# A change to a kernel

A Trainium2 kernel in raw Bass. Each change is traced through the code before it is run; then its result is given, and at the end why.

## The inputs

From the reference program:

~~~python
D_MODEL = 1024
BATCH = 1
SEQ = 512
DEPTH = 4
N_MIXERS = 3
N_MLA_LAYERS = (DEPTH + 2) // 3
N_SWA_LAYERS = (DEPTH + 1) // 3
N_FOX_LAYERS = DEPTH // 3
BLOCK = 128
NEG_INF = -1e30
RMS_EPS = 1e-6
LN_EPS = 1e-5
DEEPNORM_ALPHA = (2 * DEPTH) ** 0.25
DEEPNORM_BETA = (8 * DEPTH) ** -0.25
MLA_HEADS = 16
MLA_NOPE_DIM = 64
MLA_ROPE_DIM = 32
MLA_V_DIM = 64
MLA_Q_RANK = 384
MLA_KV_RANK = 256
ROPE_THETA = 10000.0
MLA_WIDTH = MLA_HEADS * MLA_V_DIM
MLA_IN = MLA_Q_RANK + MLA_KV_RANK + MLA_ROPE_DIM + MLA_WIDTH
SWA_Q_HEADS = 16
SWA_KV_HEADS = 4
SWA_GROUP = SWA_Q_HEADS // SWA_KV_HEADS
SWA_HEAD_DIM = 64
WINDOW = 128
SWA_WIDTH = SWA_Q_HEADS * SWA_HEAD_DIM
SWA_KV_WIDTH = SWA_KV_HEADS * SWA_HEAD_DIM
SWA_IN = 2 * SWA_WIDTH + 2 * SWA_KV_WIDTH
FOX_HEADS = 16
FOX_HEAD_DIM = 64
FOX_WIDTH = FOX_HEADS * FOX_HEAD_DIM
FOX_IN = 4 * FOX_WIDTH + FOX_HEADS
DEPTH_2 = 1
HEAD_DIM = 64
MIX_WIDTH = D_MODEL
GROUP_WIDTH = MIX_WIDTH // 4
CONV_WIDTH = 3
IDX_HEADS = 8
def setup_inputs(seed=0):
    out = dict(first_inputs(seed))
    for name, value in second_inputs(seed + 1).items():
        if name != "x":
            out[name + "_2"] = value
    return out
def setup_inputs(seed=0):
    import zlib
    import numpy as np
    out = dict(_drawn_inputs(seed))
    spreads = {}
    factors = {'mla_q_norm': 8.0, 'mla_kv_norm': 8.0, 'swa_sinks': 7.72, 'g_ple_2': 23.548}
    for name, (base, spread) in spreads.items():
        noise = np.random.default_rng([zlib.crc32(name.encode()), seed]).standard_normal(out[name].shape)
        drawn = base * np.exp(spread * noise) if base else spread * noise
        out[name] = jnp.asarray(drawn.astype(out[name].dtype))
    for name, factor in factors.items():
        out[name] = (out[name] * factor).astype(out[name].dtype)
    return out
~~~

## The kernel

This version passes the check below. Parts that the changes do not touch are left out, as marked.

~~~python
from contextlib import ExitStack
import numpy as np
import concourse.bass as bass
from concourse import mybir
F32 = mybir.dt.float32
F32R = mybir.dt.float32r
I32 = mybir.dt.int32
ALU = mybir.AluOpType
ACT = mybir.ActivationFunctionType
P = 128
S = 512
T = S // P
D = 1024
KD = D // P
# ... lines 15 to 28 left out
D_FF = 2816
KF = D_FF // P
KF_A = 16
# ... lines 32 to 37 left out
RING = 4
RAW = 3
LEAD = 3
UNIT = 1024
CAUSAL_KEYS = [128, 256, 384, 512]
WINDOW_KEYS = [128, 256, 256, 256]
VF_PARTS = [(0, 3), (3, 6), (6, 8)]
# ... lines 45 to 50 stand in the diff
def plan_units(w):
    units = []
    def tile(name, src, c0, n=P):
        units.append((name, KD, n, [(None, 0, n, reads(src, c0, c0 + n))], 0))
    def values(src, c0):
        for half in range(2):
            units.append(("v", KD // 2, 256, [(None, 0, 256, reads(src[half * 512:(half + 1) * 512, :], c0, c0 + 256))], 0))
    def rows(name, src, n, first=0):
        for k in range(first, first + n):
            units.append((name, 1, D, [(0, 0, D, src[k * P:(k + 1) * P, :])], 0))
    def mla(j):
# ... lines 62 to 99 left out
        rows("out", w["mla_w_out"][j], KD)
    mla(0)
# ... lines 102 to 110 stand in the diff
        tile("gate", swa, D + 512 + i * P)
    rows("out", w["swa_w_out"][0], KD)
    fox = w["fox_w_in"][0]
    for k0, k1 in VF_PARTS:
        units.append(("vf", k1 - k0, 256 + HEADS, [(None, 0, 256, reads(fox[k0 * P:k1 * P, :], 2 * D, 2 * D + 256)),
# ... lines 116 to 131 left out
    cq, iq, ik, iw, dq = 1024, 1792, 2304, 2368, 2376
# ... lines 133 to 136 left out
        tile("iq", w_in, iq + i * P)
    for c in range(2):
        for part in range(3):
# ... lines 140 to 155 left out
    for lo, hi in ((0, KF_A), (KF_A, KF)):
        for m in range(lo, hi):
            tile("ff_gate", w["w_gate_up_2"][0], m * P)
            tile("ff_up", w["w_gate_up_2"][0], D_FF + m * P)
# ... lines 160 to 163 left out
def build(nc, w, consts, out):
    units = plan_units(w)
    ctx = ExitStack()
    with ctx:
# ... lines 168 to 172 left out
        OTh, OTl = sb("OTh", [P, KD, S], F32R), sb("OTl", [P, KD, S], F32R)
        QKh, QKl = sb("QKh", [P, 8, S], F32R), sb("QKl", [P, 8, S], F32R)
        AB = sb("AB", [P, 8192])
        x_tok = AB[:, 0:T * D].rearrange("p (t n) -> p t n", t=T)
        V = sb("V", [P, T, 256])
        VV = [V, sb("V_odd", [P, T, 256])]
        G = sb("G", [P, 8, S])
        PB = AB[:, T * D:8192]
# ... lines 181 to 205 left out
        banks = ctx.enter_context(nc.psum_tensor("banks", [P, 8, S], F32))
        bank = [banks[:, i, :] for i in range(8)]
# ... lines 208 to 214 left out
        vec = [PB[:, 0:1024], PB[:, 1024:2048]]
        YT = PB[:, 2048:3072]
        HT = [YT, PB[:, 3072:4096]]
# ... lines 218 to 224 left out
        grp = sem("grp")
        bank_free = [sem("bank_free0"), sem("bank_free1")]
        g_hi = sem("g_hi")
# ... lines 228 to 235 left out
        y_done = sem("y_done")
        y_sum = sem("y_sum")
        y3 = sem("y3")
        x_new = sem("x_new")
        dev_done = sem("dev_done")
        src_done = sem("src_done")
        xt_done = sem("xt_done")
        xt_hi, xt_lo = sem("xt_hi"), sem("xt_lo")
# ... lines 244 to 247 left out
        win_in, tri_in, pool_in, p_in, rel_in, onehot_in, rel_dma = (
            sem(n) for n in ("win_in", "tri_in", "pool_in", "p_in", "rel_in", "onehot_in", "rel_dma"))
# ... lines 250 to 291 left out
        place = {}
        slot_at, raw_at, fix_at, n_fix = [0] * RAW, [], [], 0
        for u, unit in enumerate(units):
# ... lines 295 to 298 left out
        def view(t, u, ring):
            _, nk, ncol, _, _ = units[u]
# ... lines 301 to 385 left out
        def _(pe):
# ... lines 387 to 391 left out
            def unit(name):
                assert units[c.u][0] == name, (name, units[c.u][0])
                pe.wait_ge(lo_done, c.u + 1)
                h, l = view(w_hi, c.u, RING), view(w_lo, c.u, RING)
                c.u += 1
                return h, l
# ... lines 398 to 413 left out
            opened = []
            def columns(part, lo, hi, first, last):
                h, l, o, n0 = part
                nk, m = h.shape[1], h.shape[2]
                for k in range(nk):
                    mm = three(o[0:m, lo - n0:hi - n0], h[:, k, :], l[:, k, :], XTh[:, k, lo:hi], XTl[:, k, lo:hi],
                               first and k == 0, last and k == nk - 1)
                    if last and k < nk - 1:
                        weave()
                return mm
            def tile(name, n0=0):
                if opened:
                    part, done = opened.pop(0)
                    assert part[3] == n0
                    mm = columns(part, n0, done, False, True)
                else:
                    h, l = unit(name)
                    mm = columns((h, l, begin(), n0), n0, S, True, True)
# ... lines 432 to 455 stand in the diff
                tile(name)
                for h in heads:
                    ready[c.head + h] = c.g
            def pair_values(p):
                values()
                ready_pv[c.pair + p] = c.g
            def values(head=0):
                parts = [unit("v"), unit("v")]
                for half in range(2):
                    o = begin()
                    for t in (2 * half, 2 * half + 1):
                        ts = slice(t * P, (t + 1) * P)
                        for k in range(KD):
# ... lines 469 to 475 left out
            def attention(heads, between=None):
# ... lines 477 to 493 left out
                def turn(i):
                    hd, a = heads[i], a0 + i
                    pe.wait_ge(p_done, a + 1)
                    for j in (0, 1, 3, 2):
                        if j != 3 and a:
                            pe.wait_ge(t_free, 3 * (a - 1) + j + 1)
                        for t in hd.tiles(j):
                            col = hd.at[t] + j * P - ((t + 1) * P - hd.keys[t])
                            o = (hd.pn[1] if j == 3 else 0) + (t - j) * P
                            mm = nc.tensor.transpose(bank[PT_BANK[j]][:, o:o + P], SB[a % 2][:, col:col + P], ident[:, :])
                        if j != 1:
                            mm.then_inc(t_done, 1)
# ... lines 506 to 527 left out
            def pair_attention(pairs, fill, ahead):
                a0, n_pairs = c.pair, len(pairs)
                t_first = [c.tch + 2 * len(pairs[0].t_chunks) * i for i in range(n_pairs)]
                def scores(i, ch):
# ... lines 532 to 553 left out
                    for t in pr.s_chunks[ch]:
                        ts, ks, cols = at(t)
                        if pr.aug:
                            rows, r0, _ = pr.aug
# ... lines 558 to 569 left out
                def turn(i, x, ch):
                    if i < 0 or ch >= len(pairs[i].t_chunks):
                        return
                    pr, a = pairs[i], a0 + i
                    pe.wait_ge(pnorm, 2 * a + x + 1)
                    if c.tch >= 2:
                        pe.wait_ge(pt_free, c.tch - 1)
                    o = 0
                    for j in pr.t_chunks[ch]:
                        for t in pr.tiles(j):
                            col = pr.at[t] + j * P - ((t + 1) * P - pr.keys[t])
                            mm = nc.tensor.transpose(bank[4 + c.tch % 2][:, o:o + P], SBP[a % 2][x][:, col:col + P], ident[:, :])
                            o += P
                    mm.then_inc(pt_done, 1)
                    c.tch += 1
# ... lines 585 to 640 left out
            def row_step(k, t, src, part, first, last):
                for half in range(2):
                    ah, al = src(k, slice(t * P, (t + 1) * P))
                    hs = slice(half * S, (half + 1) * S)
                    mm = three(bank[2 * t + half][:, :], ah, al, part[0][:, 0, hs], part[1][:, 0, hs], first, last)
# ... lines 646 to 651 left out
            def out_ahead(name, src, k, chunk_at=None):
                pe.wait_ge(ps_free, c.sch)
                if chunk_at:
                    groups_stored(pe, chunk_at(k))
                else:
                    pe.wait_ge(po_lo, c.pair + k + 1)
                begun.append(unit(name))
# ... lines 659 to 665 stand in the diff
                held = RING if last else 0
                for k in range(n - held):
                    ahead = k < len(begun)
                    if chunk_at:
                        groups_stored(pe, chunk_at(k))
                    elif paired:
                        pe.wait_ge(po_lo, c.pair - KD + k + 1)
                    part = begun[k] if ahead else unit(name)
                    for t in range(T):
# ... lines 675 to 680 left out
                        mm = row_step(k, t, src, part, k == 0 and (first or t == T - 1), False)
                    gone.append(mid(mm))
                if not last:
                    return
                begun.clear()
                if chunk_at:
                    groups_stored(pe, chunk_at(n - 1))
                elif paired:
# ... lines 689 to 714 stand in the diff
                    pe.wait_ge(src_done, c.src + 1)
                    c.src += 1
                else:
                    pe.wait_ge(*ready)
                for half in range(2):
                    for i in range(4):
                        ch = 4 * half + i
                        mm = nc.tensor.transpose(bank[2 * t + half][:, i * P:(i + 1) * P],
                                                 src(t)[:, ch * P:(ch + 1) * P], ident[:, :])
                    mm.then_inc(xt_done, 1)
                    c.xt += 1
            def of(*tiles):
                return lambda k, ts: (tiles[0][:, k, ts], tiles[1][:, k, ts])
            def mla(j):
# ... lines 729 to 817 left out
                        query(i + 3)
# ... lines 819 to 833 stand in the diff
            pe.wait_ge(pool_cst, 2)
            for n in range(2):
# ... lines 836 to 847 stand in the diff
                elif pos == 2 and -1 <= i < 7:
                    tile("gate")
            pair_attention(swa_pairs(), fill, lambda k: out_ahead("out", of(OTh, OTl), k))
            vf = []
            def value_part(o, t, n):
                ts = slice(t * P, (t + 1) * P)
                k0, k1 = VF_PARTS[n]
                for k in range(k0, k1):
                    mm = three(o[:, 0:256 + HEADS], XTh[:, k, ts], XTl[:, k, ts], vf[n][0][:, k - k0, :], vf[n][1][:, k - k0, :],
                               k == 0, k == KD - 1)
                return mm
            def value_rows(t, at):
                place[c.g] = at
                o = begin()
# ... lines 862 to 871 stand in the diff
                    for x in range(2):
# ... lines 873 to 879 stand in the diff
            released()
            ready_pv[c.pair] = c.g
            def fill(i, pos):
# ... lines 883 to 902 left out
                    tile("gate")
# ... lines 904 to 923 stand in the diff
                keys = CAUSAL_KEYS[t]
# ... lines 925 to 929 left out
                for half in range(2):
                    for p, (qp, kp) in enumerate(((QKh, QKh), (QKh, QKl), (QKl, QKh))):
# ... lines 932 to 962 left out
            def src(k, ts):
                return OTh[:, OUT_ORDER[k], ts], OTl[:, OUT_ORDER[k], ts]
            def chunk_at(k):
# ... lines 966 to 989 stand in the diff
            for cc in range(2):
                place[c.g] = cc
                o = begin()
                pe.wait_ge(p_in, 16)
# ... lines 994 to 1001 stand in the diff
                gone.append(mid(row_step(k, ROWS[3], src, ple[k], k == 0, False)))
            for k in range(4, KD - 2):
                part = unit("ple_gate")
                for t in range(T):
                    mm = row_step(k, t, src, part, False, False)
                gone.append(mid(mm))
            parts = []
            def project(t):
                pe.wait_ge(ple_sg, t + 1)
                for i in range(2):
                    mm = row_step(i, t, of(QKh, QKl), parts[2 + i], i == 0, i == 1)
                mm.then_inc(y_done, 1)
                c.tile += 1
            for t in range(T):
# ... lines 1016 to 1021 left out
                mm.then_inc(y_done, 1)
# ... lines 1023 to 1029 left out
        def _(sp):
            sp.dma_start(ident[:, :], consts["ident"]).then_inc(ident_in, 16)
            for t in range(T):
                sp.dma_start(x_tok[:, t, :], w["x"][0, t * P:(t + 1) * P, :]).then_inc(x_in[t], 16)
# ... lines 1034 to 1038 left out
            for u in range(NU):
                if u >= RAW:
                    sp.wait_ge(lo_done, u - RAW + 1)
                if u == conv0:
                    sp.wait_ge(rel_dma, 16 * 8)
                    sp.wait_ge(xt_lo, mark["mixed"])
# ... lines 1045 to 1056 left out
            for t in range(T):
                sp.wait_ge(fin, t + 1)
                sp.dma_start(out[0, t * P:(t + 1) * P, :], x_tok[:, t, :]).then_inc(out_done, 16)
            sp.wait_ge(out_done, 16 * T)
        @block.scalar
        def _(act):
# ... lines 1063 to 1072 left out
            def early():
                split(c.u + LEAD)
                c.early = True
            def advance(n=1):
                for _ in range(n):
                    if not c.early:
                        split(c.u + LEAD)
                    c.early = False
                    c.u += 1
# ... lines 1082 to 1086 left out
            def group():
                act.wait_ge(grp, c.g + 1)
                c.g += 1
                return bank[place.get(c.g - 1, PROJ + (c.g - 1) % 2)]
            def stored(ins):
                ins.then_inc(bank_free[(c.g - 1) % 2], 1)
            def hi(dst, src, scale=1.0):
                nc.scalar.activation(dst, src, ACT.Copy, scale=scale).then_inc(g_hi, 1)
                c.hi += 1
            def pair(slot):
# ... lines 1097 to 1123 left out
            def attention(heads, between=None):
# ... lines 1125 to 1136 left out
                def turned(i):
# ... lines 1138 to 1166 left out
            def pair_attention(pairs, fill):
                a0, n_pairs = c.pair, len(pairs)
                def exps(i, x):
# ... lines 1170 to 1172 left out
                    b, n0 = a % 2, 4 * x
# ... lines 1174 to 1182 left out
                def norm(i, x):
                    if not 0 <= i < n_pairs or pairs[i].gate is not None:
                        return
                    pr, b = pairs[i], (a0 + i) % 2
                    c.inv += 1
                    act.wait_ge(pinv, c.inv)
                    for t in range(T):
                        sc = pr.score(b, x, t)
                        ins = nc.scalar.activation(sc, sc, ACT.Copy, scale=ri[:, b, 4 * x + t:4 * x + t + 1])
                    ins.then_inc(pnorm, 1)
                def turned(i):
# ... lines 1194 to 1241 left out
            def spill(t):
                act.dma_start(x_spill[t], x_tok[:, t, :]).then_inc(x_out, 16)
                c.spill += 1
            def reload(src):
                if c.spill:
                    act.wait_ge(x_out, 16 * c.spill)
                for t in ROWS:
                    act.dma_start(x_tok[:, t, :], src(t)).then_inc(x_back[t], 16)
            def turned_tile(t, save=False):
                ts = slice(t * P, (t + 1) * P)
                for half in range(2):
                    act.wait_ge(xt_done, c.xt + 1)
                    c.xt += 1
                    nc.scalar.activation(XTh[:, 4 * half:4 * half + 4, ts],
                                         bank[2 * t + half][:, :].rearrange("p (k n) -> p k n", k=4), ACT.Copy)\
                        .then_inc(xt_hi, 1)
                if save:
                    spill(t)
# ... lines 1260 to 1277 left out
            def rms(src):
# ... lines 1279 to 1283 left out
            def x_squares(t):
                act.wait_ge(x_new, c.sq + 1)
                c.sq += 1
                rms(x_tok[:, t, :])
            def y_squares(t, last_saved):
                if last_saved and t == T - 1:
                    act.wait_ge(y_sum, 1)
                else:
                    act.wait_ge(y_done, c.tile + 1)
                c.tile += 1
                rms(banks[:, 2 * t:2 * t + 2, :].rearrange("p a b -> p (a b)"))
# ... lines 1295 to 1322 stand in the diff
                    act.dma_start(COS[rows, :], consts["rope"][0:ROPE, :]).then_inc(rope_in[j], 16)
                    act.dma_start(SIN[rows, :], consts["rope"][ROPE:2 * ROPE, :]).then_inc(rope_in[j], 16)
            def mla(j):
                def latent(i):
                    advance()
# ... lines 1328 to 1342 left out
                for n in range(1, 4):
                    nc.scalar.activation(QKh[ROPE * n:ROPE * n + ROPE, 7, :], QKh[0:ROPE, 7, :].bitcast(F32), ACT.Copy).then_inc(kr_done, 1)
                for i in range(5):
                    act.wait_ge(c_tmp, 5 * j + i + 1)
                    nc.scalar.activation(OTh[:, i, :], G[:, 2 + i, :], ACT.Copy).then_inc(c_hi, 1)
# ... lines 1348 to 1365 left out
                def fill(i, pos):
# ... lines 1367 to 1373 left out
                    elif i % 2 and i < 5:
                        g = (i + 3) // 2
                        if pos == 1:
                            rope(g)
                            query(i + 3)
                            if i < 0:
                                advance()
# ... lines 1381 to 1385 left out
                    elif pos == 1 and i < 7:
                        advance()
# ... lines 1388 to 1391 left out
                groups_stored(act, c.g)
# ... lines 1393 to 1399 stand in the diff
                turned_tile(t)
            for u in range(LEAD):
# ... lines 1402 to 1404 left out
            mla(0)
# ... lines 1406 to 1414 stand in the diff
                nn = 512 if n == 0 else REL_L - 512
                stored(nc.scalar.activation(REL_V[:, n * 512:n * 512 + nn], o[0:8, 0:nn], ACT.Copy, scale=1.0 / SCALE))
# ... lines 1417 to 1428 stand in the diff
                elif pos == 2 and -1 <= i < 7:
                    advance()
# ... lines 1431 to 1437 left out
            layer_tail(save=True)
            act.wait_ge(rel_dma, 16 * 8)
            act.wait_ge(xt_lo, c.xt)
# ... lines 1441 to 1461 left out
            def pair_tile(slot):
                advance()
                hi(QKh[:, slot, :], group()[:, :])
# ... lines 1465 to 1498 left out
            layer_tail(save=True)
            mla(1)
            act.wait_ge(xt_lo, c.xt)
            advance()
            o = group()
            nc.scalar.activation(IW, o[HD:HD + IDX_HEADS, :], ACT.Copy)
            for x in range(2):
                hi(QKh[HD * x:HD * x + HD, 4, :], o[0:HD, :])
            def index_query(i):
                advance()
# ... lines 1509 to 1514 stand in the diff
            c.own += 1
            act.wait_ge(own, c.own)
# ... lines 1517 to 1523 stand in the diff
                for h in range(4):
# ... lines 1525 to 1530 left out
            def pair_tile(slot):
                advance()
                hi(QKh[:, slot, :], group()[:, :])
            def pool_tile(cc):
                advance()
# ... lines 1536 to 1555 left out
            from_tmp(OTh[:, 3, :])
# ... lines 1557 to 1565 left out
            reload(lambda t: x_spill[t])
# ... lines 1567 to 1573 stand in the diff
                    stored(nc.scalar.activation(SG[m % 2], group()[:, :], ACT.Silu))
                    advance()
# ... lines 1576 to 1578 left out
                if lo == 0:
                    advance(hi_m)
                    act.wait_ge(w_mid, mark["y3"])
# ... lines 1582 to 1588 stand in the diff
            for t in range(T):
                act.wait_ge(y_done, c.tile + max(1, 2 * t))
# ... lines 1591 to 1594 left out
        def _(dve):
# ... lines 1596 to 1600 left out
            def group():
                dve.wait_ge(grp, c.g + 1)
                c.g += 1
                return bank[place.get(c.g - 1, PROJ + (c.g - 1) % 2)]
            def stored(ins):
                ins.then_inc(bank_free[(c.g - 1) % 2], 1)
            def lo(dst, src, h):
# ... lines 1608 to 1610 left out
            def pair(slot):
# ... lines 1612 to 1645 left out
            def attention(heads, between=None):
# ... lines 1647 to 1675 left out
                def norm(i):
                    hd, a = heads[i], a0 + i
                    b = a % 2
                    dve.wait_ge(exp_done, a + 1)
                    if hd.sink is not None:
                        link(nc.vector.tensor_tensor(rs[:, b, 0:4], rs[:, b, 0:4], es[:, b, 0:4], ALU.add))
                    link(nc.vector.reciprocal(ri[:, b, 0:4], rs[:, b, 0:4]))
                    for t in range(T):
                        ins = nc.vector.tensor_scalar(hd.score(b, t), hd.score(b, t), ri[:, b, t:t + 1], None, ALU.mult)
                    ins.then_inc(p_done, 1)
# ... lines 1686 to 1695 left out
                def rest(i):
# ... lines 1697 to 1701 left out
                    lo(l[rows, ch, :], src, h[rows, ch, :]).then_inc(bank_free[(g - 1) % 2], 1)
# ... lines 1703 to 1718 left out
            def pair_attention(pairs, fill):
# ... lines 1720 to 1758 left out
                def norm(i, x):
                    if not 0 <= i < n_pairs:
                        return
                    pr, a = pairs[i], a0 + i
                    b, ns = a % 2, slice(4 * x, 4 * x + 4)
                    dve.wait_ge(pexp, 2 * a + x + 1)
                    if pr.sinks is not None:
                        link(nc.vector.tensor_tensor(rs[:, b, ns], rs[:, b, ns], es[:, b, ns], ALU.add))
                    if pr.gate is None:
                        nc.vector.reciprocal(ri[:, b, ns], rs[:, b, ns]).then_inc(pinv, 1)
                        return
                    link(nc.vector.reciprocal(ri[:, b, ns], rs[:, b, ns]))
                    for t in range(T):
                        ins = nc.vector.tensor_scalar(pr.score(b, x, t), pr.score(b, x, t), ri[:, b, 4 * x + t:4 * x + t + 1],
                                                      None, ALU.mult, ALU.add, accum_out=unused[:, t:t + 1])
                    ins.then_inc(pnorm, 1)
# ... lines 1775 to 1818 left out
                c.pair += n_pairs
            def low(t):
                ts = slice(t * P, (t + 1) * P)
                for half in range(2):
                    dve.wait_ge(xt_hi, c.xt + 1)
                    c.xt += 1
# ... lines 1825 to 1842 stand in the diff
            def h_norm(n, t, gain):
                r = inverse()
                if n > 1:
                    dve.wait_ge(xt_done, xt0[0] + 2 * (n - 1))
                nc.vector.scalar_tensor_tensor(HT[t % 2], x_tok[:, t, :], r, gain, ALU.mult, ALU.mult).then_inc(src_done, 1)
            def ln_tail(i):
                xt0[0] = c.xt
                def make(n, t):
# ... lines 1851 to 1853 left out
                    dve.wait_ge(y_done, c.tile + 1)
                    c.tile += 1
                    y = y_of(t)
                    link(nc.vector.scalar_tensor_tensor(y, x_tok[:, t, :], ALPHA, y, ALU.mult, ALU.add))
# ... lines 1858 to 1860 left out
                    c.ln += 1
                    dve.wait_ge(ln_var, c.ln)
# ... lines 1863 to 1873 stand in the diff
                    if i == 0:
                        dve.wait_ge(vec_in[n], 32)
                    if n == 4:
                        dve.wait_ge(x_back[t], 16 * 5)
                    y = y_of(t)
                    c.tile += 1
                    if last_saved and t == T - 1:
                        dve.wait_ge(y_done, c.tile)
                        nc.vector.tensor_tensor(y, y, Y3, ALU.add).then_inc(y_sum, 1)
# ... lines 1883 to 1889 stand in the diff
                    c.g += 1
                    stored(nc.vector.reciprocal(DV[n], DV[n]))
                    groups_stored(dve, c.g)
                    for i in range(lo, hi):
                        nc.vector.scalar_tensor_tensor(G[:, 2 + i, :], G[:, 2 + i, :], qg[:, j, i:i + 1], DV[n],
                                                       ALU.mult, ALU.mult).then_inc(c_tmp, 1)
                def low_latent(i):
                    dve.wait_ge(c_hi, 5 * j + i + 1)
                    nc.vector.tensor_tensor(OTl[:, i, :], G[:, 2 + i, :], OTh[:, i, :].bitcast(F32), ALU.subtract).then_inc(c_lo, 1)
# ... lines 1899 to 1904 left out
                lo(QKl[0:ROPE, 7, :], RA[0:ROPE, :], QKh[0:ROPE, 7, :]).then_inc(kr_done, 1)
# ... lines 1906 to 1968 left out
            for t in range(T):
                low(t)
            dve.wait_ge(cst, N_CST)
            dve.wait_ge(ident_in, 16)
            nc.vector.tensor_scalar(nsink[:, :], sink[:, :], -1.0, None, ALU.mult)
# ... lines 1974 to 1987 stand in the diff
                    query_pair(i + 3)
# ... lines 1989 to 1993 left out
            for rows in (QKh, QKl):
# ... lines 1995 to 2007 left out
            def pair_tile(slot):
                o = group()
                stored(lo(QKl[:, slot, :], o[:, :], QKh[:, slot, :]))
# ... lines 2011 to 2041 left out
            lo(QKl[0:HD, 4, :], o[0:HD, :], QKh[0:HD, 4, :])
            stored(lo(QKl[HD:P, 4, :], o[0:HD, :], QKh[HD:P, 4, :]))
# ... lines 2044 to 2050 stand in the diff
                t, h0 = 1 + n // 2, n % 2 * 4
                for h in range(4):
# ... lines 2053 to 2104 left out
            def pair_tile(slot):
                o = group()
                stored(lo(QKl[:, slot, :], o[:, :], QKh[:, slot, :]))
# ... lines 2108 to 2149 left out
            for t in range(T):
# ... lines 2151 to 2153 left out
                dve.wait_ge(y_done, c.tile + min(2 * t + 3, 2 * T))
# ... lines 2155 to 2158 left out
                nc.vector.tensor_tensor(x_tok[:, t, :], x_tok[:, t, :], YT, ALU.add).then_inc(fin, 1)
        @block.gpsimd
        def _(pool):
# ... lines 2162 to 2168 left out
            def fix(u):
                if u < NU and units[u][4]:
                    _, nk, ncol, _, _ = units[u]
# ... lines 2172 to 2254 left out
    for group, names in ((w, {n: inputs[n] for n in _INS}), (consts, tables())):
# ... lines 2256 to 2263 left out
~~~

## The check

Each version is built for the chip and then run in the instruction-level simulator with its race detector on. The run must end, and the outputs must be finite and agree with the reference within bounds. A version can fail by a data race, a semaphore race, a deadlock, NaN or inf, wrong values, a read of memory that it has not written, or a refusal by the build. The simulator fills memory that was never written with NaN and refuses most reads of bytes that still belong to an earlier tile. The race detector takes semaphore waits and drains, with what follows from them, as order. Queue order serves between TensorE's matmuls and transposes, except in the row-tile case below; on another engine it does not order a compute instruction's write after an earlier compute instruction's read, whatever the distance. It also counts as data races, when nothing orders them, two engines on one PSUM bank and 32-partition quadrant, reads included; two matmuls from different row tiles of one tiling mode into one bank and quadrant; and two Pool instructions in which different Q7 cores both read or both write the same 16 partitions, the cores being counted from each operand's start partition. A wait on an engine's compute instruction covers its earlier compute instructions. Most reads of SBUF or PSUM bytes last written under another tensor's name are refused, padding included.

## Change 1, to the kernel above

~~~diff
--- before.py
+++ after.py
@@ -45,6 +45,7 @@
 FOX_VALUES = {-1: 1, 2: 2, 5: 3}
 OUT_ORDER = (0, 1, 2, 3, 6, 7, 4, 5)
 ROWS = (3, 2, 1, 0)
+TURNS = {"ln": {(1, 3): 0, (2, 3): 1, (3, 3): 2}, "rms": {(2, 1): 0, (3, 1): 1}, "ln_rms": {(3, 1): 0, (3, 2): 1}}
 MLA_OUT = [5, 6, 7, 3, 4, 0, 1, 2]
 def reads(src, c0, c1):
     return src[:, c0:c1].rearrange("(k p) n -> p k n", p=P)
@@ -102,9 +103,9 @@
     swa = w["swa_w_in"][0]
     for i in range(2):
         tile("k", swa, D + i * P)
+    tile("q", swa, 0)
     values(swa, D + 256)
-    for i in range(2):
-        tile("q", swa, i * P)
+    tile("q", swa, P)
     for i in range(8):
         if i + 2 < 8:
             tile("q", swa, (i + 2) * P)
@@ -432,24 +433,33 @@
                 end(mm)
                 weave()
                 released()
-            def open_half(name, n0):
+            def open_half(name, n0=0):
                 n = len(opened)
-                if n == 2:
-                    place[c.g + n] = 4
+                if n >= 2:
+                    place[c.g + n] = 2 + n
                 h, l = unit(name)
                 part = (h, l, begin(n), n0)
                 columns(part, 256, S, True, False)
                 opened.append((part, 256))
-            def halves(*batches):
-                def early(n):
-                    if n < len(batches):
-                        for name, n0 in batches[n]:
-                            open_half(name, n0)
-                    elif opened[0][0][3] < P:
-                        part = opened[0][0]
-                        columns(part, P, 256, False, False)
-                        opened[0] = (part, P)
+            def early_ln(*names):
+                def early(turn):
+                    open_half(names[0])
+                    open_half(names[1])
+                    turn(3)
+                    open_half(names[2])
                 return early
+            def early_ff(turn):
+                open_half("ff_gate")
+                turn(2)
+                open_half("ff_up")
+                open_half("ff_gate")
+                turn(3)
+            def early_mixed(turn):
+                open_half("ik")
+                for _ in range(3):
+                    open_half("iq", P)
+                turn(2)
+                turn(3)
             ready, ready_v = {}, {}
             ready_q, ready_pv, ready_rope, mixed_at = {}, {}, {}, {}
             def head_tile(name, *heads):
@@ -659,7 +669,7 @@
                 for t in range(2):
                     row_step(k, t, src, begun[k], k == 0, False)
                     weave()
-            def out_rows(name, n, src, first=True, last=True, turned=None, lag=1, chunk_at=None, early=None):
+            def out_rows(name, n, src, first=True, last=True, turned=None, turn_at=None, chunk_at=None, early=None):
                 paired = bool(begun)
                 if not begun:
                     groups_stored(pe, c.g)
@@ -689,26 +699,23 @@
                     pe.wait_ge(po_lo, c.pair)
                 parts = []
                 at0 = c.xt
+                def turn(n_row):
+                    turn_tile(ROWS[n_row], turned)
                 for n_row, t in enumerate(ROWS):
                     for i in range(held):
                         if n_row == 0:
                             parts.append(unit(name))
-                        if lag == 2 and n_row >= 2 and i == held - 1:
-                            turn_tile(ROWS[n_row - 2], turned)
                         mm = row_step(n - held + i, t, src, parts[i], False, i == held - 1)
                         if n_row == T - 1 and i < held - 1:
                             gone.append(mid(mm))
-                    mm.then_inc(y_done, 1)
-                    c.tile += 1
-                    if lag == 1 and n_row:
-                        turn_tile(ROWS[n_row - 1], turned)
+                        if i == held - 1:
+                            mm.then_inc(y_done, 1)
+                            c.tile += 1
+                        if (n_row, i) in turn_at:
+                            turn(turn_at[n_row, i])
                 gone.append((y_done, c.tile))
                 pe.wait_ge(xt_lo, at0 + 4)
-                for n_row in range(T - lag, T):
-                    early(n_row - (T - lag))
-                    turn_tile(ROWS[n_row], turned)
-                pe.wait_ge(xt_lo, at0 + 6)
-                early(lag)
+                early(turn)
                 pe.wait_ge(xt_lo, c.xt)
             def turn_tile(t, src, ready=None):
                 if ready is None:
@@ -819,15 +826,20 @@
                 def src(k, ts):
                     return OTh[:, MLA_OUT[k], ts], OTl[:, MLA_OUT[k], ts]
                 pair_attention(mla_pairs(), fill, lambda k: out_ahead("out", src, k))
-                out_rows("out", KD, src, turned=(lambda t: HT[t % 2]) if j else (lambda t: x_tok[:, t, :]), lag=2 if j else 1,
-                         early=halves((("ik", 0), ("iq", P)), (("iq", P),)) if j else halves((("k", 0), ("k", 0))))
+                out_rows("out", KD, src, turned=(lambda t: HT[t % 2]) if j else (lambda t: x_tok[:, t, :]),
+                         turn_at=TURNS["ln_rms" if j else "ln"], early=early_mixed if j else early_ln("k", "k", "q"))
             pe.wait_ge(ident_in, 16)
             for t in range(T):
                 turn_tile(t, lambda t: x_tok[:, t, :], (x_in[t], 16))
             pe.wait_ge(xt_lo, c.xt)
             mla(0)
+            def pair_tile(name, p):
+                tile(name)
+                ready_q[c.pair + p] = c.g
             for i in range(2):
                 tile("k")
+            pair_tile("q", 0)
+            place[c.g] = 5
             values()
             pe.wait_ge(onehot_in, 16)
             pe.wait_ge(cst, N_CST)
@@ -836,12 +848,8 @@
                 o = begin()
                 nn = 512 if n == 0 else REL_L - 512
                 end(nc.tensor.matmul(o[0:8, 0:nn], rel_t[:, :], REL_1H[:, n * 512:n * 512 + nn], start=True, stop=True))
-            def pair_tile(name, p):
-                tile(name)
-                ready_q[c.pair + p] = c.g
             def fill(i, pos):
                 if pos == 0 and i == -2:
-                    pair_tile("q", 0)
                     pair_tile("q", 1)
                 elif pos == 1 and -1 <= i < 5:
                     pair_tile("q", i + 3)
@@ -862,10 +870,7 @@
                 for n in range(3):
                     mm = value_part(o, t, n)
                 end(mm)
-            def vf_early(n):
-                if n:
-                    value_rows(ROWS[2], 4)
-                    return
+            def vf_early(turn):
                 o = [begin(x) for x in range(2)]
                 for m in range(3):
                     vf.append(unit("vf"))
@@ -873,7 +878,10 @@
                         mm = value_part(o[x], ROWS[x], m)
                         if m == 2:
                             end(mm)
-            out_rows("out", KD, of(OTh, OTl), turned=lambda t: x_tok[:, t, :], early=vf_early)
+                turn(3)
+                pe.wait_ge(xt_lo, c.xt - 2)
+                value_rows(ROWS[2], 4)
+            out_rows("out", KD, of(OTh, OTl), turned=lambda t: x_tok[:, t, :], turn_at=TURNS["ln"], early=vf_early)
             value_rows(ROWS[3], 5)
             released()
             released()
@@ -904,20 +912,19 @@
                 elif pos == 3 and i in FOX_VALUES:
                     pair_values(2 * FOX_VALUES[i])
             pair_attention(fox_pairs(), fill, lambda k: out_ahead("out", of(OTh, OTl), k))
-            out_rows("out", KD, of(OTh, OTl), turned=lambda t: x_tok[:, t, :], early=halves((("c", 0), ("c", 0))))
+            out_rows("out", KD, of(OTh, OTl), turned=lambda t: x_tok[:, t, :], turn_at=TURNS["ln"], early=early_ln("c", "c", "c"))
             mla(1)
             mark["mixed"] = c.xt
             tile("ik")
             at_ik = c.g
-            tile("iq", n0=P)
-            tile("iq", n0=P)
+            for _ in range(3):
+                tile("iq", n0=P)
             o = begin()
             groups_stored(pe, at_ik)
             for t in range(1, T):
                 mm = nc.tensor.transpose(o[:, IDX_HEADS * (t - 1):IDX_HEADS * t], IW[:, t * P:(t + 1) * P],
                                          ident[HD:HD + IDX_HEADS, HD:HD + IDX_HEADS])
             end(mm)
-            tile("iq", n0=P)
             tile("iq", n0=P)
             def idx_block(n):
                 t, h0 = 1 + n // 2, n % 2 * 4
@@ -966,24 +973,26 @@
                 return at_mixed if k < 4 else mixed_at[c.pair - 8 + k]
             pe.wait_ge(idx_r, 24)
             pair_attention(rel_pairs(), fill, lambda k: out_ahead("out", src, k, chunk_at))
-            out_rows("out", KD, src, turned=lambda t: HT[t % 2], lag=2, chunk_at=chunk_at,
-                     early=halves((("ff_gate", 0), ("ff_up", 0)), (("ff_gate", 0),)))
+            out_rows("out", KD, src, turned=lambda t: HT[t % 2], turn_at=TURNS["rms"], chunk_at=chunk_at, early=early_ff)
             ple = []
             def ple_step(k, t):
                 row_step(k, t, of(XTh, XTl), ple[k], k == 0, False)
-            def ple_early(n):
-                for k in (2 * n, 2 * n + 1) if n < 2 else (0, 1):
-                    if n < 2:
-                        ple.append(unit("ple_gate"))
-                    for t in ROWS[0:2] if n < 2 else ROWS[2:3]:
+            def ple_early(turn):
+                for k in range(4):
+                    ple.append(unit("ple_gate"))
+                    for t in ROWS[0:2]:
                         ple_step(k, t)
+                    if k in (0, 2):
+                        turn(2 + k // 2)
+                pe.wait_ge(xt_lo, c.xt - 2)
+                ple_step(0, ROWS[2])
             for lo, hi in ((0, KF_A), (KF_A, KF)):
                 for m in range(lo, hi):
                     tile("ff_gate")
                     tile("ff_up")
                 out_rows("down", hi - lo, lambda k, ts: (ff_dst[lo + k][0][:, ff_dst[lo + k][2], ts],
                                                          ff_dst[lo + k][1][:, ff_dst[lo + k][2], ts]),
-                         first=lo == 0, last=lo > 0, turned=lambda t: HT[t % 2], lag=2, early=ple_early)
+                         first=lo == 0, last=lo > 0, turned=lambda t: HT[t % 2], turn_at=TURNS["rms"], early=ple_early)
                 if lo == 0:
                     mark["y3"] = c.sq
                     pe.wait_ge(y3, 2)
@@ -994,8 +1003,8 @@
                 for t in range(T):
                     mm = nc.tensor.transpose(o[:, t * P:(t + 1) * P], misc[:, 256 * t + cc * P:256 * t + (cc + 1) * P], ident[:, :])
                 end(mm)
-            ple_step(2, ROWS[2])
-            ple_step(3, ROWS[2])
+            for k in range(1, 4):
+                ple_step(k, ROWS[2])
             groups_stored(pe, c.g)
             src = of(XTh, XTl)
             for k in range(4):
@@ -1295,28 +1304,39 @@
             def ln_deviation():
                 c.ln += 1
                 deviation([(0, 1, mv[:, 1:2], 1.0, 1)], (ln_var, c.ln))
-            def normed_tail(n, y=True, last_saved=False, save=False):
+            def rms_tail(n, last_saved=False):
                 advance(n - LEAD)
-                for i in range(T + 2):
-                    if 2 <= i < T:
-                        turned_tile(ROWS[i - 2], save)
-                    if i < T:
-                        if y:
-                            y_squares(ROWS[i], last_saved)
-                        else:
-                            ln_deviation()
-                    if 0 < i <= T:
+                for i in range(T):
+                    if i == T - 1:
+                        advance(2)
+                    if i >= 2:
+                        turned_tile(ROWS[i - 2])
+                    if i:
                         x_squares(ROWS[i - 1])
-                    if i == 2:
-                        advance(2)
-                    elif i == 3:
-                        advance(LEAD - 2)
-                    elif i >= T:
-                        turned_tile(ROWS[i - 2], save)
-                        if i == T:
-                            early()
-                if not y:
-                    c.tile += T
+                    y_squares(ROWS[i], last_saved)
+                advance(LEAD - 2)
+                x_squares(ROWS[T - 1])
+                turned_tile(ROWS[2])
+                turned_tile(ROWS[3])
+                early()
+            def layer_tail_normed():
+                advance(KD - LEAD)
+                ln_deviation()
+                ln_deviation()
+                x_squares(ROWS[0])
+                x_squares(ROWS[1])
+                advance()
+                turned_tile(ROWS[0], True)
+                turned_tile(ROWS[1], True)
+                advance(LEAD - 1)
+                ln_deviation()
+                ln_deviation()
+                early()
+                x_squares(ROWS[2])
+                x_squares(ROWS[3])
+                turned_tile(ROWS[2], True)
+                turned_tile(ROWS[3], True)
+                c.tile += T
             def rope_tables(j):
                 for n in range(4):
                     rows = slice(ROPE * n, ROPE * n + ROPE)
@@ -1393,7 +1413,7 @@
                 reload((lambda t: x_spill[t]) if j else (lambda t: w["x"][0, t * P:(t + 1) * P, :]))
                 vectors(3 * j, w["ln_g"][3 * j], w["ln_b"][3 * j], *([w["g_mix_pre_2"][0]] if j else []))
                 if j:
-                    normed_tail(KD, y=False, save=True)
+                    layer_tail_normed()
                 else:
                     layer_tail(save=True)
             for t in range(T):
@@ -1406,9 +1426,13 @@
             act.wait_ge(xt_lo, c.xt)
             act.dma_start(misc[:, 0:256], consts["window"]).then_inc(win_in, 16)
             act.dma_start(REL_1H, consts["onehot"]).then_inc(onehot_in, 16)
+            def query_pair(p):
+                advance()
+                hi(QKh[:, 4 + p % 4, :], group()[:, :])
             for i in range(2):
                 advance()
                 doubled(2 * i)
+            query_pair(0)
             value_units()
             for n in range(2):
                 o = group()
@@ -1417,12 +1441,8 @@
             groups_stored(act, c.g)
             def rel_rows(h):
                 act.dma_start(scratch[h:h + 1, 0:32], REL_V[h:h + 1, None, 0:REL_L].to_broadcast([1, 32, REL_L])).then_inc(rel_dma, 16)
-            def query_pair(p):
-                advance()
-                hi(QKh[:, 4 + p % 4, :], group()[:, :])
             def fill(i, pos):
                 if pos == 0 and i == -2:
-                    query_pair(0)
                     query_pair(1)
                 elif pos == 1 and -1 <= i < 5:
                     query_pair(i + 3)
@@ -1509,6 +1529,7 @@
                 hi(QKh[:, i, 0:S - P], group()[:, 0:S - P])
             index_query(0)
             index_query(1)
+            index_query(2)
             stored(nc.scalar.activation(iw_t[:, :, :], group()[:, 0:3 * IDX_HEADS].rearrange("p (t h) -> p t h", t=3), ACT.Copy))
             act.dma_start(V2, consts["counts"]).then_inc(pool_in, 16)
             nc.scalar.activation(PB[:, 3840:4096], zmask[:, 0:256], ACT.Copy).then_inc(own, 1)
@@ -1517,7 +1538,6 @@
             for i in range(4):
                 r = HD * (i % 2)
                 act.dma_start(POOL_W[i // 2][r:r + HD, r:r + HD], w["pool_w_2"][0, i]).then_inc(pool_in, 16)
-            index_query(2)
             index_query(3)
             def idx_block(n):
                 keys = CAUSAL_KEYS[1 + n // 2]
@@ -1567,7 +1587,7 @@
             vectors(4, w["g_mix_post_2"][0], w["g_ffn_pre_2"][0])
             act.dma_start(misc[:, 0:D].rearrange("p (t n) -> p t n", t=T),
                           w["p_2"][0, 0].rearrange("(t p) n -> p t n", p=P)).then_inc(p_in, 16)
-            normed_tail(KD)
+            rms_tail(KD)
             for lo, hi_m in ((0, KF_A), (KF_A, KF)):
                 for m in range(lo, hi_m):
                     advance()
@@ -1582,7 +1602,7 @@
                     for half in range(2):
                         nc.scalar.activation(Y3[:, half * S:half * S + S], bank[6 + half][:, :], ACT.Copy).then_inc(y3, 1)
             vectors(5, w["g_ffn_post_2"][0], w["g_ple_2"][0])
-            normed_tail(KF - KF_A, last_saved=True)
+            rms_tail(KF - KF_A, last_saved=True)
             for cc in range(2):
                 hi(QKh[:, cc, :], group()[:, :])
             advance(KD + 2)
@@ -1825,18 +1845,6 @@
                     ks = slice(4 * half, 4 * half + 4)
                     nc.vector.tensor_tensor(XTl[:, ks, ts], bank[2 * t + half][:, :].rearrange("p (k n) -> p k n", k=4),
                                             XTh[:, ks, ts].bitcast(F32), ALU.subtract).then_inc(xt_lo, 1)
-            def tail(make, norm=None):
-                lag = 2 if norm else 1
-                for i in range(T + lag):
-                    if norm and 2 <= i < T:
-                        low(ROWS[i - 2])
-                    if i < T:
-                        make(i, ROWS[i])
-                        c.src += 1
-                    if norm and 0 < i <= T:
-                        norm(i - 1, ROWS[i - 1])
-                    if i >= (T if norm else 1):
-                        low(ROWS[i - lag])
             def y_of(t):
                 return banks[:, 2 * t:2 * t + 2, :].rearrange("p a b -> p (a b)")
             xt0 = [0]
@@ -1863,11 +1871,23 @@
                     link(nc.vector.scalar_tensor_tensor(y, y, mv[:, 0:1], vec[0], ALU.subtract, ALU.mult))
                     r = inverse()
                     ins = nc.vector.scalar_tensor_tensor(x_tok[:, t, :], y, r, vec[1], ALU.mult, ALU.add)
-                    if i == 3:
-                        ins.then_inc(x_new, 1)
-                    else:
-                        ins.then_inc(src_done, 1)
-                tail(make, (lambda n, t: h_norm(n, t, V[:, :, :].rearrange("p a b -> p (a b)"))) if i == 3 else None)
+                    ins.then_inc(x_new if i == 3 else src_done, 1)
+                def norm(n):
+                    h_norm(n, ROWS[n], V[:, :, :].rearrange("p a b -> p (a b)"))
+                if i == 3:
+                    for n in (0, 2):
+                        make(n, ROWS[n])
+                        make(n + 1, ROWS[n + 1])
+                        norm(n)
+                        norm(n + 1)
+                        low(ROWS[n])
+                        low(ROWS[n + 1])
+                    return
+                for n in range(T):
+                    make(n, ROWS[n])
+                    if n:
+                        low(ROWS[n - 1])
+                low(ROWS[T - 1])
             def rms_tail(n, last_saved=False):
                 xt0[0] = c.xt
                 def make(i, t):
@@ -1883,7 +1903,15 @@
                     r = inverse()
                     link(nc.vector.scalar_tensor_tensor(y, y, r, vec[0], ALU.mult, ALU.mult))
                     nc.vector.tensor_tensor(x_tok[:, t, :], x_tok[:, t, :], y, ALU.add).then_inc(x_new, 1)
-                tail(make, lambda i, t: h_norm(i, t, vec[1]))
+                for i in range(T):
+                    if i >= 2:
+                        low(ROWS[i - 2])
+                    if i:
+                        h_norm(i - 1, ROWS[i - 1], vec[1])
+                    make(i, ROWS[i])
+                h_norm(T - 1, ROWS[T - 1], vec[1])
+                low(ROWS[2])
+                low(ROWS[3])
             def mla(j):
                 def scaled(n, lo, hi):
                     dve.wait_ge(rms_dev, 2 * j + n + 1)
@@ -1974,14 +2002,14 @@
             mla(0)
             for i in range(2):
                 doubled(2 * i)
-            c.g += 4
-            dve.wait_ge(win_in, 16)
             def query_pair(p):
                 o = group()
                 stored(lo(QKl[:, 4 + p % 4, :], o[:, :], QKh[:, 4 + p % 4, :]))
+            query_pair(0)
+            c.g += 4
+            dve.wait_ge(win_in, 16)
             def fill(i, pos):
                 if pos == 0 and i == -2:
-                    query_pair(0)
                     query_pair(1)
                     dve.wait_ge(x_out, 16 * T)
                 elif pos == 1 and -1 <= i < 5:
@@ -2044,7 +2072,7 @@
             for i in range(4):
                 o = group()
                 stored(lo(QKl[:, i, 0:S - P], o[:, 0:S - P], QKh[:, i, 0:S - P]))
-                if i == 1:
+                if i == 2:
                     c.g += 1
             groups_stored(dve, c.g)
             def idx_block(n):
~~~

### Trace

1. The hunks, in order.
 - `TURNS` is added: per-tail tables of (row, step) to the row being turned.
 - `plan_units`: the SWA unit order becomes k, k, q0, v, v, q1.
 - PE: `open_half` places its third and later openings in bank 2+n. `halves` gives way to `early_ln`, `early_ff` and `early_mixed`.
 - PE `out_rows`: `lag` is replaced by `turn_at`, and the two tail turns and the waits on `xt_lo` move into `early(turn)`.
 - PE `mla`: new arguments. Main: `pair_tile("q", 0)` moves before `values()`, with `place[c.g] = 5`.
 - PE `vf_early`, the FOX tail, three `iq` tiles before the IW transposes, `early_ff`, `ple_early`, and `ple_step` for k 1 to 3.
 - ACT: `normed_tail` splits into `rms_tail` and `layer_tail_normed`; `query_pair(0)` and `index_query(2)` move.
 - DVE: `tail` is unrolled; `query_pair(0)` and the `c.g` skip move.

2. Do the unit streams match? SWA PE takes "k","k" from `opened`, then "q" from `opened`, then `values()` with two "v", then "q" in `fill`. The plan is k,k,q0,v,v,q1, then q2 onward. `early_ln("k","k","q")` consumes k,k,q0 in order. For FOX, three "c" units are opened, as the old code opened two; the FOX order is left out, but the next consumers are `index`/`ik` tiles. `early_mixed` takes ik and three iq; the plan prints `tile("iq", w_in, iq + i * P)` in a loop, and the old code consumed ik, iq, iq, iq, iq with nothing taking a unit between. `early_ff` takes gate, up, gate, equal to the plan's alternation. Every `unit(name)` asserts its name, and these agree.

3. Where do the openings land? `begin(n)` uses bank `place.get(c.g+n, PROJ+(c.g+n)%2)`. The old code put n = 2 in bank 4; 2+2 = 4 is unchanged. The new n = 3 goes to 2+3 = 5. With `bank[2*t + half]`, row t owns banks 2t and 2t+1; ROWS = (3,2,1,0) gives rows banks 6,7 then 4,5 then 2,3 then 0,1. PROJ must therefore be 6 (banks 6 and 7, freed first), in line with `place[c.g] = 4` as third and `value_rows(ROWS[3], 5)` as fourth. Banks 4 and 5 belong to ROWS[1] = 2.

4. Is bank 4 or 5 free when opened? `pe.wait_ge(xt_lo, at0 + 4)` precedes `early`; `low` adds two per row, so rows 3 and 2 are lowered, and banks 6, 7, 4, 5 have been read for the last time by ACT `xt_hi` and DVE `xt_lo`. Four rows' turns must then be in the right order.
 "ln": (1,3):0, (2,3):1, (3,3):2, then turn(3) in `early`. The four turns are complete.
 "ln_rms": (3,1):0, (3,2):1, then turns 2 and 3 in `early_mixed`. "rms": (2,1):0, (3,1):1, then turns 2 and 3 in `early_ff` and `ple_early`. Each table gives 0 to 3 once, in order.

5. Does the held loop reach those indices? `held = RING` = 4 if `last`, so i runs 0 to 3. With `last` false, held = 0 and the function returns before. In the "ln" case the `y_done` increment precedes turn at i == 3, as before.

6. Can a turn deadlock against the tail? DVE "ln" order: make0, make1, low0, make2, low1, make3, low2, low3. turn(0) after row 1's `y_done`, needs `src_done` 1 from make0. turn(1) needs make1, which needs `y_done` 2. turn(2) after `y_done` 4 needs make2. `at0+4` needs low1, after make2. turn(3) needs make3. No cycle. ACT `layer_tail` is left out and unchanged, but does it call `advance` where units are needed?

7. Unit supply in the "ln" tail. `open_half(names[2])` now comes after turn(3), and a third unit is consumed before `tile`. A unit needs `lo_done`, produced from ACT `split(c.u + LEAD)` with LEAD 3. `layer_tail` advances KD in all, ending with ACT split through u0+KD-1+3, so three units past the down/out rows are split. If `early` is called, a fourth is split. Three openings in "ln" fit within LEAD. The old FOX tail consumed 3 vf units in `vf_early` before the last turn with the same `layer_tail`, so the third is split before row 3's `turned_tile`, and the new third opening, after turn(3), is not earlier. Closed.

8. Supply in `early_mixed`: four openings before turn(2). ACT `layer_tail_normed`: advance(5), two deviations, two squares, advance(1), turned 0 and 1, advance(2), two deviations, `early()`. Advances total 5+1+2 = 8 = KD, so splits reach u0+7+3 = u0+10, and `early` splits u0+11: the fourth unit. `early` precedes `x_squares(ROWS[2])` and the turn of row 2. Four units are thus split by ACT before it waits on turn(2). A split also needs ring slots: RING = 4, so unit u0+11 replaces u0+7, whose last use is the last `row_step`; the `gone` entry `(y_done, c.tile)` covers it. u0+8 replaces u0+4, the first held unit, whose `mid` comes at n_row 3, i = 0.

9. Now row 3 on PE: turn(0) at (3,1) and turn(1) at (3,2) wait for `src_done` from DVE norm0 and norm1. DVE order: make0, make1, norm0, norm1, low0, low1, make2. Those need ACT deviation 0, 1 and squares 0, 1, with y rows 0 and 1 done. ACT before squares: advance(5) splits through u0+4+3 = u0+7, needing slots up to u0+3, released in the non-held loop. advance() then splits u0+8, needing u0+4's `mid` at (3,0), issued before (3,1). ACT then turns rows 0 and 1 on `xt_done` from turns at (3,1) and (3,2). advance(2) splits u0+9 and u0+10, needing `mid`s of (3,1), (3,2). DVE make2 needs `y_done` 3, given at row 2. Nothing is circular. ACT's third deviation waits on DVE make2, after low0 and low1, which need `xt_hi`: supplied before. `early` needs `y_done` 4, and PE reaches it at (3,3). Then make3 needs deviation 4.

10. DVE `h_norm` writes `HT[t % 2]`: guards `xt_done >= xt0 + 2(n-1)` for n > 1. norm2 writes the slot of n = 0, needing turn 0 complete: 2(2-1) = 2. Good. Does YT alias `HT[0]` in use by DVE alone? That pairing is unchanged. x_tok is saved in `turned_tile(…, True)` after `x_new`; unaffected by order since `spill(t)` follows `xt_hi`, which follows `src_done`.

11. Semaphore order of `ln_var`, `x_new` and the shared `deviation`. ACT dev0, dev1, sq0, sq1. DVE make0 waits for dev0 in `inverse()`; does make1 overwrite `mv` before dev0's read? make1 starts after make0's `inverse()`. ACT sq0 and sq1 then run back to back: `rms` writes a statistic and a deviation. Old `normed_tail` ran sq(i-1) after dev(i), with DVE make(i) then norm(i-1), the deviation buffer read by `inverse()` for each. New: dev1 follows dev0 on ACT only after DVE make1 has supplied `mv`, after make0's `inverse`. But sq1 needs `x_new` 2 only, which make1 supplies before norm0 runs. ACT sq0's output and sq1's output may both exist before norm0's `inverse()` reads sq0's. Is the deviation slot single? The lines of `rms`, `deviation` and `inverse` (1260 to 1283, 1612 to 1645) are left out. In the old sequence, i = 1: dev(1), sq(0), then i = 2: turned, dev(2), sq(1); DVE make1 used dev1, norm0 used sq0, so at the old i = 1 ACT could write sq0 while DVE still read dev1 in make1: sq0 needs `x_new` 1 from make0 only, which comes before make1's `inverse`. The old code therefore already let two deviations be pending, which needs at least two slots or a wait.

12. How many pending in the new order? sq0 can be written while make1 still holds dev1; sq1 needs `x_new` 2, after dev1's read. So at most dev1 with sq0, then sq0 with sq1. Then dev2 needs make2, after norm1. In `rms_tail` ACT runs sq(i-1) then y(i), and DVE norm(i-1) then make(i): y(i) may run while norm(i-1) is pending, and x(i) needs make(i). Two slots alternating in a common order would serve. ACT order for ln: d0,d1,s0,s1,d2,d3,s2,s3; DVE: make0, make1, norm0, norm1 alike. For rms: y0; x0,y1; x1,y2; x2,y3; x3, and DVE: make0; norm0, make1; norm1, make2; alike. A counter-based slot agrees on both sides.

13. `rms_tail` blockage. ACT: advance(n-3), y0, x0, y1, turned0, x1, y2, advance(2), turned1, x2, y3, advance(1), x3, turned2, turned3, early. `y_squares` at i = 3 needs row 3's `y_done`, which PE gives after turn(0) at (2,1) and turn(1) at (3,1). turn(0) needs norm0, needing x0 only, and row 2's progress before y2 is not required. turn(1) needs norm1: x1, needing make1 on y1. DVE before norm1 does low0 at i = 2, needing turned0 from ACT, before x1. Good. turned1 on ACT follows advance(2), which splits u0+n and u0+n+1, replacing held units 0 and 1 and needing their `mid` at (3,0) and (3,1). The turn(1) entry at (3,1) comes after `gone.append(mid(mm))` of i = 1, and its own inputs do not need the splits. Fine. advance(1) needs (3,2). `early_ff` opens one unit, then turn(2), then two more: all three are split before x3. Bank 7 for the first, 6 for the second, 4 for the third, free by `at0+4`. DVE low1 occurs at i = 3, before norm2: good.

14. `ple_early` takes four units, with turn(2) after k = 0 and turn(3) after k = 2; `early` on ACT comes last, after turned3. The fourth unit (k = 3) comes after turn(3): ACT can reach it. Then `xt_lo >= c.xt - 2` frees row 1's banks 2,3 for `ple_step(0, ROWS[2])`, and XT columns of row 1 need low2. The first steps read rows 3 and 2, covered by `at0+4`. Later k = 1..3 on ROWS[2] finish the sequence; row 0 begins at k = 0 for ROWS[3].

15. `place[c.g] = 5` before `values()`: c.g after k,k,q is the first of two value groups; banks without it go by parity. q0 sat at bank 4, PROJ parity for groups g0,g1; g2 in 4, g3 in 5, g4 parity of g0. Does `begin()` wait `bank_free` for group c.g-2? Bank 5's last use was row 2's y, lowered. `stored` on bank_free[g%2] stays in group order on both engines: ACT and DVE take k,k,q0, then v,v. DVE `c.g += 4` covers two v and two REL groups. Before: k,k,v,v,r,r,q0; now k,k,q0,v,v,r,r,q1. Consistent. Do attention banks conflict? `pair_attention` turn uses bank 4 + tch%2 = banks 4, 5, for `ready_q` scores; the transposes follow `exp`, `pnorm`, long after q0's stores, and scores wait on `ready_q` groups. `values` precedes on PE and its store is awaited via `groups_stored`.

16. Does q0's early write hit live data? `query_pair(0)` writes `QKh[:, 4]`. At that time the MLA attention's QK readers are finished, since `out_rows` ran. `k` writes slots 0 to 3 in the same way. Does the REL code use QK 4? `REL_1H` and `REL_V` names are left out; `act.dma_start(REL_1H, …)` is issued before, after `xt_lo` waits. The old `query_pair(0)` followed `groups_stored(act, c.g)`, which covered the REL matmuls and stores. If REL_1H or REL_V aliased QK slot 4 this would break, but their definitions are unseen; no printed line supports an alias.

17. `index_query(2)` now precedes the IW store on ACT; PE group order is ik, iq, iq, iq, IW, iq; DVE skips after i == 2. Its QKh slot 2 write comes no later than slot 3's. `at_ik` still guards IW. Bank: iq opened at n = 2 and 3 are groups c.g+2 and c.g+3 (banks 4, 5), the IW group is parity. `early_mixed` opens with n0 = P over columns 256 to S; `tile` finishes `columns(part, n0, 256)` and needs `part[3] == n0`: `tile("iq", n0=P)` matches, ik uses 0. FOX and SWA use 0.

18. The removed `halves` extended `opened[0]` to P for row 2 of n0 < P; without it `done` stays 256, and `tile` covers n0 to 256 in one go, after `xt_lo >= c.xt`. `has_written`: the early part uses `first` on columns 256 to 511 and the late part `first=False` in `columns(part, n0, done, False, True)`. The first matmul cleared the bank's bits for the quadrants, so late columns overwrite at first touch and accumulate after, as the Trainium skill's PSUM page gives. Between them, other openings use other banks.

19. Weighing: unit names, split supply, turn order, bank ownership and group counts agree in every tail. The riskiest new access is the write of banks 4 and 5 by the third and fourth openings, closed by `pe.wait_ge(xt_lo, at0 + 4)`. What remains is the unseen deviation slots and REL aliases. The forecast is a pass, with a race as the leading alternative.

Verdict before the run: it passes the check (chance of passing: 71 in 100).

### Result

The version passed the check. It also gave the right result on a Trainium2 chip.

## Why change 1 passed

A near version failed with a data race:

~~~text
PsumBankConflict: PSUM bank conflict (core 0): DVE READ(banks) and the earlier Activation READ(banks) both use PSUM bank 7, partitions 0-31, and nothing orders them: the earlier instruction is Activation instruction #980 and engine DVE is only synchronized with Activation instructions through #979.
Prior Instruction I-12820 : ACT Activation wait:S[grp]>=190 out=[dt.float32@iw_t_set:[[24, 128], [1, 24]]] in=[dt.float32@banks_set+3584:[[4096, 128], [1, 24]], 0, 1, 0] func=ActivationFunctionType.Copy  update:S[bank_free1]++1
[cut]
~~~

From that version to this one:

~~~diff
--- before.py
+++ after.py
@@ -1322,7 +1322,8 @@
             def layer_tail_normed():
                 advance(KD - LEAD)
-                for i in range(2):
-                    ln_deviation()
-                    x_squares(ROWS[i])
+                ln_deviation()
+                ln_deviation()
+                x_squares(ROWS[0])
+                x_squares(ROWS[1])
                 advance()
                 turned_tile(ROWS[0], True)
@@ -1330,7 +1331,7 @@
                 advance(LEAD - 1)
                 ln_deviation()
-                x_squares(ROWS[2])
                 ln_deviation()
                 early()
+                x_squares(ROWS[2])
                 x_squares(ROWS[3])
                 turned_tile(ROWS[2], True)
@@ -2072,5 +2073,5 @@
                 o = group()
                 stored(lo(QKl[:, i, 0:S - P], o[:, 0:S - P], QKh[:, i, 0:S - P]))
-                if i == 1:
+                if i == 2:
                     c.g += 1
             groups_stored(dve, c.g)
~~~

The place where the near version broke is the group count on DVE. PE now runs `ik`, three `iq`, the `IW` transposes, then the last `iq`, and ACT calls `index_query(2)` before its `iw_t` store. DVE has no part in the `IW` group, so it must skip that one group after its third query: `if i == 2:`.

The near version kept `if i == 1:`. The message's ACT instruction waits for `S[grp]>=190`, so `IW` is group 189, on bank 7 by parity, with `bank_free1`. `ik` is then 185 and the first three queries 186, 187 and 188, the last on bank 5 through `place[c.g + n] = 2 + n`. Skipping after i = 1 drops 188, so DVE's third `lo` likely reads group 189 in bank 7. It is ordered only through ACT #979, likely `index_query(2)`; #980 is the `iw_t` store. Two readers on one bank and quadrant conflict: the message reports it, and the Trainium skill's PSUM page counts reads against reads.

The near version also ran ACT as deviation, squares, deviation, while the DVE code here runs make, make, norm, norm. The passing order agrees on both engines; what that mismatch alone does is not run.

The trace in hindsight. The forecast was right. Step 17 decided it, matching PE's `ik, iq, iq, iq, IW, iq` with "DVE skips after i == 2".
Step 1, "the waits on `xt_lo` move into `early(turn)`": false; `at0 + 4` and the closing `c.xt` wait stay in `out_rows`, and only `at0 + 6` goes.
Step 2, "the next consumers are `index`/`ik` tiles": false; `mla(1)` comes next, before `tile("ik")`.
Step 7, "The old FOX tail consumed 3 vf units": false; `vf_early` is passed to the SWA layer's `out_rows`.
Step 15, "ACT and DVE take k,k,q0, then v,v": false for DVE, whose `c.g += 4` skips both value groups.
Steps 7, 11, 12, 15 and 16 rested partly on left-out lines: `layer_tail`, the deviation slots, `begin`, the REL buffers. The pass settles their doubts for the simulator, and the chip run gave the right result.

To carry over. When a change moves a group that one engine does not read, recount the group index on every engine and move that engine's skip with it. When it reorders a tail, compare the order of producers and consumers on the two engines.
